# A change to a kernel

A Trainium2 kernel in raw Bass. Each change is traced through the code before it is run; then its result is given, and at the end why.

## The inputs

From the reference program:

~~~python
D_MODEL = 1024
BATCH = 1
SEQ = 512
DEPTH = 2
CHUNK = 64
EPS = 1e-6
ROPE_THETA = 10000.0
A_WIDTH = 512
A_GROUPS = 4
A_GROUP_DIM = A_WIDTH // A_GROUPS
A_BLOCK = 128
B_HEADS = 4
B_HEAD_DIM = 128
B_WIDTH = B_HEADS * B_HEAD_DIM
IDX_HEADS = 8
IDX_DIM = 64
TOPK_MAX = 256
Q_BLOCK = 128
SPLIT_SIZES = (A_WIDTH, A_WIDTH, A_WIDTH,
               B_WIDTH, B_WIDTH, B_WIDTH, B_WIDTH,
               IDX_HEADS * IDX_DIM, IDX_DIM, IDX_HEADS,
               D_MODEL, D_MODEL)
IN_WIDTH = sum(SPLIT_SIZES)
kernel_name = "hybrid_gmlp_dsa_gated_trunk"
_drawn_inputs = setup_inputs
def setup_inputs(seed: int = 0) -> dict:
    key = jax.random.key(seed)
    ks = jax.random.split(key, 16)
    f32 = jnp.float32
    nrm = lambda k, shape, scale: jax.random.normal(k, shape, f32) * scale
    return {
        "x": jax.random.normal(ks[0], (BATCH, SEQ, D_MODEL), f32),
        "norm_g": 1.0 + nrm(ks[1], (DEPTH, D_MODEL), 0.02),
        "w_in": nrm(ks[2], (DEPTH, D_MODEL, IN_WIDTH), D_MODEL ** -0.5),
        "gate_b": nrm(ks[3], (DEPTH, 2, D_MODEL), 0.02),
        "a_ln_g": 1.0 + nrm(ks[4], (DEPTH, A_WIDTH), 0.02),
        "a_ln_b": nrm(ks[5], (DEPTH, A_WIDTH), 0.02),
        "a_ws": nrm(ks[6], (DEPTH, A_GROUPS, A_BLOCK, A_BLOCK), A_BLOCK ** -0.5),
        "a_bs": 1.0 + nrm(ks[7], (DEPTH, A_GROUPS, A_BLOCK), 0.02),
        "q_norm_g": 1.0 + nrm(ks[8], (DEPTH, B_HEAD_DIM), 0.02),
        "k_norm_g": 1.0 + nrm(ks[9], (DEPTH, B_HEAD_DIM), 0.02),
        "w_oa": nrm(ks[10], (DEPTH, A_WIDTH, D_MODEL), A_WIDTH ** -0.5),
        "w_ob": nrm(ks[11], (DEPTH, B_WIDTH, D_MODEL), B_WIDTH ** -0.5),
        "w_out": nrm(ks[12], (DEPTH, D_MODEL, D_MODEL), D_MODEL ** -0.5),
    }
def setup_inputs(seed=0):
    import zlib
    import numpy as np
    out = dict(_drawn_inputs(seed))
    spreads = {}
    factors = {'norm_g': 3.473,
     'gate_b': 8.0,
     'a_ln_g': 8.0,
     'a_ln_b': 8.0,
     'a_bs': 8.0,
     'q_norm_g': 8.0,
     'k_norm_g': 8.0}
    for name, (base, spread) in spreads.items():
        noise = np.random.default_rng([zlib.crc32(name.encode()), seed]).standard_normal(out[name].shape)
        drawn = base * np.exp(spread * noise) if base else spread * noise
        out[name] = __import__('jax').numpy.asarray(drawn.astype(out[name].dtype))
    for name, factor in factors.items():
        out[name] = (out[name] * factor).astype(out[name].dtype)
    return out
~~~

## The kernel

This version passes the check below. Parts that the changes do not touch are left out, as marked.

~~~python
from contextlib import ExitStack
import concourse.bass as bass
import numpy as np
from concourse import mybir
from concourse.alu_op_type import AluOpType as ALU
F32 = mybir.dt.float32
F32R = mybir.dt.float32r
ACT = mybir.ActivationFunctionType
AX = mybir.AxisListType
P = 128
DEPTH, SEQ, D = 2, 512, 1024
CHUNK = 64
EPS = 1e-6
ROPE_THETA = 10000.0
A_WIDTH, A_GROUPS = 512, 4
HEADS, DH = 4, 128
IH, ID = 8, 64
# ... lines 18 to 22 left out
TILES = SEQ // P
ORDER = [1, 0, 3, 2]
assert TOPK >= P
KD = D // P
W512 = 512
SMALL = ID + IH
INDEX = IH * ID + SMALL
ROT_I = (IH + 1) * ID
# ... lines 31 to 34 left out
SILU_HALF = 0.5
GROUPS = [
# ... lines 37 to 41 left out
    ("gb", "w_in", COL["gb"], 4), ("gb", "w_in", COL["gb"] + W512, 4),
# ... lines 43 to 45 left out
N_PARAMS = 5
TOKEN_MAJOR = {"iq", "k", "q", "vb", "va", "out"}
FIRST_JOB = np.cumsum([0] + [g[3] for g in GROUPS]).tolist()
# ... lines 49 to 55 stand in the diff
W_ADDS = {"s5", "s3", "s4", "a22"}
W_HOME = {"a11": (0, 0), "a12": (0, 1), "s5": (1, 0), "s6": (1, 1), "s3": (0, 0), "s4": (1, 0), "a22": (1, 1)}
SUM_BANK = {"a11": (2, 1), "a12": (7, 3), "s5": (5, 6), "s6": (5, 6), "s3": (2, 1), "s4": (2, 1), "a22": (2, 1)}
OPENS = {"a11", "a12", "s5"}
GOES_TO = {"a11": (0, 0, 1), "a12": (0, 0, 1), "s5": (1, 1, -1), "s6": (0, 1, -1), "s3": (0, 1, -1), "s4": (1, 1, -1),
           "a22": (1, 0, 1)}
HALF_K = KD // 2
# ... lines 63 to 70 stand in the diff
    jobs_of(n) for n in ("iq", "k", "q", "vb", "va", "u", "zb", "za", "ga", "oa", "gb", "ob", "out"))
PLAIN = JOB_OUT[0]
BANK_USES = [sum(n % GBANKS == b for n in range(PLAIN)) + (b > 0) for b in range(GBANKS)]
def job_of(name, pos):
    return PLAIN + 2 * PRODUCTS.index(name) + pos
# ... lines 76 to 85 left out
IDX_STEPS = [(b, h) for b in range(1, TILES) for h in range(IH)]
# ... lines 87 to 89 left out
AFTER_MIX = {JOB_ZB[3]: [0, 1], JOB_ZA[0]: [2, 3]}
ATT_STEPS = [(h, b) for b in range(TILES) for h in range(HEADS)]
_slots = list(range(JOB_ZA[2], JOB_GA[-1] + 1)) + JOB_OA[1::2] + JOB_GB
# ... lines 93 to 99 stand in the diff
              23: [(2, 1), (3, 2)], 28: [(3, 2)], 29: [(3, 1)], **{s: [(3, 1)] for s in range(32, 43)}}
class Signal:
    def __init__(self, ctx, nc, name, per_layer, seeded=True):
        self.sem, self.per = ctx.enter_context(nc.semaphore(name)), per_layer
        self.seeded = seeded
    def at(self, layer, n):
        return layer * self.per + (self.per if self.seeded else 0) + n
class Steps:
    def __init__(self, ctx, nc, name):
        self.sem, self.n, self.waited = ctx.enter_context(nc.semaphore(name)), 0, 0
    def link(self, engine, instruction):
        self.mark(instruction)
        self.join(engine)
# ... lines 113 to 123 left out
def trunk(nc, x, norm_g, w_in, gate_b, a_ln_g, a_ln_b, a_ws, a_bs, q_norm_g, k_norm_g, w_oa, w_ob, w_out,
          ident, rope_cs, out):
    ctx = ExitStack()
    with ctx:
        def sb(name, shape, dt=F32, keep=ctx):
            return keep.enter_context(nc.sbuf_tensor(name, shape, dt))
        w_hi1 = sb("w_hi1", [P, KD, W512], F32R)
        with ExitStack() as early:
            index_hi = sb("index_hi", [P, KD, INDEX], F32R, keep=early)
            s_raw = sb("s_raw", [P, KD, SMALL], keep=early)
        w_hi0 = sb("w_hi0", [P, KD, W512], F32R)
        with ExitStack() as early:
            v_a = sb("v_a", [P, TILES, A_WIDTH], keep=early)
            with ExitStack() as inner:
                u_a = sb("u_a", [P, A_GROUPS, SEQ], keep=inner)
# ... lines 139 to 145 left out
        with ExitStack() as early:
            x_sb = sb("x_sb", [P, TILES, D], keep=early)
# ... lines 148 to 150 left out
        h_hi = sb("h_hi", [P, KD, SEQ], F32R)
        h_lo = sb("h_lo", [P, KD, SEQ], F32R)
        w_lo1 = sb("w_lo1", [P, KD, W512], F32R)
        with ExitStack() as early:
            index_lo = sb("index_lo", [P, KD, INDEX], F32R, keep=early)
        w_lo0 = sb("w_lo0", [P, KD, W512], F32R)
        with ExitStack() as early:
            q_t = sb("q_t", [P, HEADS, SEQ], keep=early)
            with ExitStack() as inner:
                k_t = sb("k_t", [P, HEADS, SEQ], keep=inner)
            with ExitStack() as inner:
                xn = sb("xn", [P, 2, D], keep=inner)
# ... lines 163 to 169 stand in the diff
            ws_raw = sb("ws_raw", [P, A_GROUPS, P], keep=early)
            ws_t = sb("ws_t", [P, A_GROUPS, P], keep=early)
            kg_bc = sb("kg_bc", [P, DH], keep=early)
            qg_bc = sb("qg_bc", [P, DH], keep=early)
        with ExitStack() as early:
            ya_hi = sb("ya_hi", [P, A_GROUPS, SEQ], F32R, keep=early)
            ya_lo = sb("ya_lo", [P, A_GROUPS, SEQ], F32R, keep=early)
        g_b = sb("g_b", [P, KD, SEQ])
        with ExitStack() as early:
            stage = sb("stage", [P, 2, ROT_I + IH], keep=early)
# ... lines 180 to 190 stand in the diff
        cq, sq, ci, si = (rope[:, :, a:b] for a, b in
                          ((0, DH // 2), (DH // 2, DH), (DH, DH + ID // 2), (DH + ID // 2, DH + ID)))
# ... lines 193 to 209 left out
        bank = [ctx.enter_context(nc.psum_tensor(f"bank{i}", [P, W512], F32)) for i in range(8)]
        def sig(name, per, seeded=True):
            return Signal(ctx, nc, name, per, seeded)
        s_x0 = [ctx.enter_context(nc.semaphore(f"x_in{t}")) for t in range(TILES)]
        s_small_in = sig("small_weights_in", 16, False)
        s_norm0 = ctx.enter_context(nc.semaphore("first_norm_in"))
        s_norm = ctx.enter_context(nc.semaphore("second_norm_in"))
# ... lines 217 to 219 left out
        s_wraw = [ctx.enter_context(nc.semaphore(f"weights_raw{i}")) for i in range(RAW)]
        s_wadd = [ctx.enter_context(nc.semaphore(f"weights_added{i}")) for i in range(RAW)]
        s_whi = sig("weights_hi", UNITS)
        s_wlo = sig("weights_lo", UNITS)
# ... lines 224 to 229 stand in the diff
        s_xt = sig("x_transposed", 2 * TILES)
        s_hhi = sig("h_hi_written", 2 * TILES)
        s_hlo = sig("h_lo_written", 2 * TILES)
        s_job = sig("job_done", NJOBS)
# ... lines 234 to 238 left out
        s_rinv = sig("heads_rstd", 2 * TILES)
        s_rot = sig("tile_rotated", 3 * TILES)
        s_rott = sig("rotated_transposed", 3 * TILES)
        s_rotc = sig("rotated_copied", 3 * TILES)
        s_ilo = sig("index_lo_written", TILES)
        s_idxp = sig("index_logits", len(IDX_STEPS))
        s_relu = sig("index_relu", len(IDX_STEPS))
        s_idx = sig("index_added", len(IDX_STEPS))
# ... lines 247 to 250 left out
        s_wsz = sig("ws_masked", 1)
        s_lnv = sig("ln_variance", 1)
        s_lnstd = sig("ln_std", 1)
        s_ln = sig("ln_applied", TILES)
        s_mix = sig("mixed", A_GROUPS)
        s_um = sig("u_times_mixed", A_GROUPS)
        s_tanh = sig("tanh_half_z", 8)
        s_zused = sig("tanh_half_z_used", 8)
        s_ya = sig("ya_ready", A_GROUPS)
        s_yahi = sig("ya_hi_written", A_GROUPS)
        s_yalo = sig("ya_lo_written", A_GROUPS)
        s_ga = sig("gate_a", KD)
        s_gb = sig("gate_b", KD)
        s_ma = sig("branch_a_gated", KD)
        s_sum = sig("branches_added", KD)
        s_mhi = sig("merged_pair_hi", KD // 2)
        s_mlo = sig("merged_pair_lo", KD // 2)
        s_bhi = sig("merged_bottom_hi", 1)
        s_blo = sig("merged_bottom_lo", 1)
        s_qk = sig("scores", len(ATT_STEPS))
        s_max = sig("score_max", len(ATT_STEPS))
        s_exp = sig("exponentials", len(ATT_STEPS))
        s_prob = sig("probs_scaled", len(ATT_STEPS))
# ... lines 274 to 276 left out
        s_yb = sig("yb_ready", TILES)
        s_ybhi = sig("yb_hi_written", HEADS)
        s_yblo = sig("yb_lo_written", HEADS)
        s_xback = sig("x_reloaded", 16, False)
        s_res = sig("residual_added", len(JOB_OUT))
        s_s5 = sig("s5_pair_made", HALF_K // 2)
        s_s5hi = sig("s5_pair_hi_written", HALF_K // 2)
        s_s5lo = sig("s5_pair_lo_written", HALF_K // 2)
        s_s6 = sig("s6_s3_made", 1)
        s_s4 = sig("s4_made", 1)
        s_shi3 = sig("s6_s3_s4_hi_written", 3)
        s_slo3 = sig("s6_s3_s4_lo_written", 3)
# ... lines 289 to 291 left out
        s_eye = ctx.enter_context(nc.semaphore("identity_in"))
        vec = Steps(ctx, nc, "vector_steps")
        act_ = Steps(ctx, nc, "scalar_steps")
        poo = Steps(ctx, nc, "gpsimd_steps")
        def seed(engine, *signals):
            for s in signals:
                engine.sem_inc(s.sem, s.per)
# ... lines 299 to 306 left out
        def slot_free(layer, g):
            if g >= 2:
                return s_job.at(layer, FIRST_JOB[g - 1])
            return s_job.at(layer, (job_of("s3", 1) + 1 if g == 0 else NJOBS) - NJOBS)
# ... lines 311 to 325 left out
        def out_home(name):
            region, upper = W_HOME[name]
            k = slice(HALF_K * upper, HALF_K * upper + HALF_K)
            return ((w_hi1, w_lo1) if region else (w_hi0, w_lo0)), k
        def home(layer, u):
            if u < OUT_U:
                g, qt = divmod(u, NQ)
# ... lines 333 to 336 left out
            used = dict(a11=FIRST_JOB[OUT_G - 1], a12=FIRST_JOB[OUT_G - 1], s5=PLAIN, s6=PLAIN, s3=job_of("a11", 1) + 1,
                        s4=job_of("s5", 1) + 1, a22=job_of("s6", 1) + 1)[name]
# ... lines 339 to 341 left out
        def top(tile, k=slice(0, HALF_K)):
            return tile[:, k, 0:SEQ // 2]
        def bottom(tile, k=slice(0, HALF_K)):
            return tile[:, k, SEQ // 2:SEQ]
        def left_operand(name):
            upper = slice(HALF_K, KD)
            return {"a11": (top(h_hi), top(h_lo)), "a12": (top(h_hi, upper), top(h_lo, upper)),
                    "a22": (bottom(h_hi, upper), bottom(h_lo, upper)), "s5": (bottom(h_hi), bottom(h_lo)),
# ... lines 350 to 363 stand in the diff
        def _(sp):
            def x_in(i):
                t = ORDER[i]
                sp.dma_start(x_sb[:, t, :], x[t * P:(t + 1) * P, :]).then_inc(s_x0[i], 16)
            x_in(0)
            for layer in range(DEPTH):
                for u in range(UNITS):
                    g, qt = divmod(u, NQ)
# ... lines 372 to 381 left out
                    else:
                        name, matrix, col, _ = GROUPS[g]
                        src = dict(w_in=w_in, w_oa=w_oa, w_ob=w_ob)[matrix][layer:layer + 1]
# ... lines 385 to 399 left out
        def _(pool):
# ... lines 401 to 404 left out
            for layer in range(DEPTH):
# ... lines 406 to 437 left out
                for n in range(2 * TILES):
# ... lines 439 to 444 left out
                    nc.gpsimd.tensor_tensor(tile, tile, g_bc[:].unsqueeze(1).to_broadcast([P, HEADS, DH]),
                                            ALU.mult).then_inc(s_xg.sem, 1)
                    pool.wait_ge(s_xg.sem, s_xg.at(layer, n + 1))
                    times_cos(TILES + n, stage[:, (TILES + n) % 2, 0:HEADS * DH], HEADS, DH, cq[:, n % TILES])
                    if n == 0:
                        pool.dma_start(stash[:, 2:4], x_sb[:, 2:4]).then_inc(s_stash2.sem, 16)
                    if n < N_PARAMS:
                        dst, src = parameters[n]
                        pool.dma_start(dst[:], src).then_inc(s_par.sem, 16)
                pool.wait_ge(s_yblo.sem, s_yblo.at(layer, HEADS))
# ... lines 455 to 468 stand in the diff
                        pool.dma_start(w_raw[:, slot], out_weights(layer, u), accum_op=ALU.add) \
                            .then_inc(s_wadd[slot], 16)
                poo.end_layer(pool)
# ... lines 472 to 478 stand in the diff
                    pe.wait_ge(s_hlo.sem, s_hlo.at(layer, 2 * (t - 1)))
                for half in range(2):
                    dst = bank[3 + 2 * (t % 2) + half]
                    for k in range(4):
                        kk = 4 * half + k
                        last = nc.tensor.transpose(dst[:, k * P:(k + 1) * P], xn[:, t % 2, kk * P:(kk + 1) * P], eye[:])
                    last.then_inc(s_xt.sem, 1)
            def transpose_rotated(layer, n):
                pe.wait_ge(s_rot.sem, s_rot.at(layer, n + 1))
                if n == 0:
                    pe.wait_ge(s_hlo.sem, s_hlo.at(layer, 2 * TILES))
# ... lines 490 to 592 left out
            def job(layer, g, j):
# ... lines 594 to 623 left out
            def index_job(layer, t):
# ... lines 625 to 631 left out
                if ORDER[t] == 0:
                    for k in range(KD):
                        if k % (KD // 2) == 0:
                            pe.wait_ge(s_hlo.sem, s_hlo.at(layer, 2 * t + k // (KD // 2) + 1))
                        if k == KD // 2 and t + 1 < TILES:
                            transpose_x(layer, t + 1)
                        last = products(bank[t % GBANKS], IH * ID, k, SMALL)
                    last.then_inc(s_job.sem, 1)
                    return
                for ks in ((range(KD // 2), range(KD // 2, KD)) if t == 0 else (range(KD),)):
# ... lines 642 to 648 stand in the diff
                        products(bank[t % GBANKS], 0, k)
                    if t == 0:
                        pe.wait_ge(s_slo.sem, s_slo.at(layer, 1))
                    pe.wait_ge(s_small.sem, s_small.at(layer, t))
                    for k in ks:
                        if t == 2 and k == KD // 2:
# ... lines 655 to 669 stand in the diff
                            out_job(layer, n)
                        else:
                            job(layer, g, j)
# ... lines 673 to 683 left out
                            mix(layer, group)
                        if n in AFTER_ATT:
# ... lines 686 to 695 stand in the diff
                sem, value = landed(layer, u)
                act.wait_ge(sem, value)
                act.wait_ge(s_job.sem, free)
                nc.scalar.activation(hi, w_raw[:, raw_slot(layer, u)], ACT.Copy).then_inc(s_whi.sem, 1)
            def merged_hi(layer, pair):
                act.wait_ge(s_sum.sem, s_sum.at(layer, 2 * pair + 2))
                k = slice(2 * pair, 2 * pair + 2)
                nc.scalar.activation(top(h_hi, k), top(g_b, k), ACT.Copy, scale=0.5).then_inc(s_mhi.sem, 1)
            def bottom_hi(layer):
                k = slice(HALF_K, KD)
                act.wait_ge(s_sum.sem, s_sum.at(layer, KD))
                nc.scalar.activation(bottom(h_hi, k), bottom(g_b, k), ACT.Copy, scale=0.5).then_inc(s_bhi.sem, 1)
# ... lines 708 to 714 stand in the diff
                    act.wait_ge(s_job.sem, s_job.at(layer, JOB_OB[-1] + 1))
                if name == "s4":
                    act.wait_ge(s_s4.sem, s_s4.at(layer, 1))
                nc.scalar.activation(left_operand(name)[0], raw_sum(name), ACT.Copy,
                                     scale=-0.5 if name == "s3" else 0.5).then_inc(s_shi3.sem, 1)
            def root(layer, dst, src, scale=1.0):
                return nc.scalar.activation(dst, src, ACT.Sqrt, bias=eps[:], scale=scale)
            def head_std(layer, n, src):
                c = HEADS * n
                for h in range(HEADS):
                    act_.mark(nc.scalar.activation(bank[7][:, h * DH:(h + 1) * DH], src[:, h * DH:(h + 1) * DH], ACT.Square,
                                                   scale=DH ** -0.5, accum_out=ms[:, c + h:c + h + 1]))
                act_.join(act)
                act_.mark(root(layer, std[:, c:c + HEADS], ms[:, c:c + HEADS]))
            def evacuate(layer, n):
                src, free = bank[n % GBANKS], s_free[n % GBANKS]
# ... lines 731 to 813 left out
            def beside(layer, n):
# ... lines 815 to 832 left out
                if n in AFTER_ATT:
# ... lines 834 to 841 left out
                    if i < len(ATT_STEPS):
                        w = P * (ATT_STEPS[i][1] + 1)
                        act.wait_ge(s_max.sem, s_max.at(layer, i + 1))
# ... lines 845 to 849 left out
                for h in SPLIT_YB.get(n, []):
                    act.wait_ge(s_yb.sem, s_yb.at(layer, TILES))
                    nc.scalar.activation(yb_hi[:, h], z_b[:, h], ACT.Copy).then_inc(s_ybhi.sem, 1)
                if n in JOB_OB:
                    d = n - JOB_OB[0]
                    if d == 0:
# ... lines 856 to 872 stand in the diff
                act.wait_ge(s_res.sem, s_res.at(layer, TILE_DONE[ORDER[t]] - len(JOB_OUT)))
# ... lines 874 to 880 stand in the diff
                used = job_of("s3", 1) if ORDER[t] < TILES // 2 else JOB_OUT[-1]
                act.wait_ge(s_job.sem, s_job.at(layer, used + 1 - NJOBS))
                for half in range(2):
                    act.wait_ge(s_xt.sem, s_xt.at(layer, 2 * t + half + 1))
# ... lines 885 to 890 stand in the diff
                if layer == 0:
                    rounded(layer, 0)
# ... lines 893 to 908 stand in the diff
                    if AFTER_QI.get(n) == 0:
                        rotated_copied(layer, n)
# ... lines 911 to 914 left out
                    if layer + 1 < DEPTH:
                        if n == JOB_OUT[9]:
                            nc.scalar.preload_act_table(ACT.Sqrt)
# ... lines 918 to 943 stand in the diff
                (hi, lo), _ = home(layer, u)
                nc.vector.tensor_tensor(lo, w_raw[:, raw_slot(layer, u)], hi.bitcast(F32), ALU.subtract) \
                    .then_inc(s_wlo.sem, 1)
            def rotate(layer, n, dst, tile, heads, dim, sin):
                w, half = heads * dim, dim // 2
                src = tile[:, 0:w].rearrange("p (h d) -> p h d", h=heads)
# ... lines 950 to 1013 left out
            def attention_max(layer, i):
# ... lines 1015 to 1023 left out
                nc.vector.tensor_scalar(neg_max[:, i:i + 1], row_max[:, i:i + 1], -ATT_SCALE, None,
                                        ALU.mult).then_inc(s_max.sem, 1)
            def merged_lo(layer, pair):
                k = slice(2 * pair, 2 * pair + 2)
                dve.wait_ge(s_mhi.sem, s_mhi.at(layer, pair + 1))
                nc.vector.scalar_tensor_tensor(top(h_lo, k), top(g_b, k), 0.5, top(h_hi, k).bitcast(F32),
                                               ALU.mult, ALU.subtract).then_inc(s_mlo.sem, 1)
            def bottom_lo(layer):
                k = slice(HALF_K, KD)
                dve.wait_ge(s_bhi.sem, s_bhi.at(layer, 1))
# ... lines 1034 to 1058 stand in the diff
                dve.wait_ge(s_shi3.sem, s_shi3.at(layer, SUMS.index(name) + 1))
                nc.vector.scalar_tensor_tensor(lo, raw_sum(name), -0.5 if name == "s3" else 0.5, hi.bitcast(F32),
                                               ALU.mult, ALU.subtract).then_inc(s_slo3.sem, 1)
            def evacuate(layer, n):
                src, free = bank[n % GBANKS], s_free[n % GBANKS]
                if n in JOB_K or n in JOB_Q:
# ... lines 1065 to 1067 left out
                    nc.vector.reciprocal(rstd[:, c:c + HEADS], std[:, c:c + HEADS]).then_inc(s_rinv.sem, 1)
                elif n in JOB_VA:
# ... lines 1070 to 1075 left out
                    else:
                        vec.link(dve, op)
                        dve.sem_inc(s_lnv.sem, 1)
                elif n in JOB_ZB:
# ... lines 1080 to 1083 left out
                    vec.link(dve, nc.vector.scalar_tensor_tensor(z_b[:, c], t_half[:, c % 2], 1.0, src[:],
                                                                 ALU.add, ALU.mult))
                    dve.sem_inc(free.sem, 1)
                    dve.sem_inc(s_zused.sem, 1)
# ... lines 1088 to 1098 stand in the diff
                    d = n - JOB_OA[0]
                    dve.wait_ge(s_job.sem, s_job.at(layer, n + 1))
                    dve.wait_ge(s_ga.sem, s_ga.at(layer, d + 1))
                    vec.link(dve, nc.vector.scalar_tensor_tensor(g_a[:, d], g_a[:, d], 1.0, src[:], ALU.add, ALU.mult))
                    dve.sem_inc(free.sem, 1)
                    dve.sem_inc(s_ma.sem, 1)
                elif n in JOB_OB:
                    d = n - JOB_OB[0]
                    dve.wait_ge(s_job.sem, s_job.at(layer, n + 1))
                    dve.wait_ge(s_gb.sem, s_gb.at(layer, d + 1))
                    vec.link(dve, nc.vector.scalar_tensor_tensor(g_b[:, d], g_b[:, d], 1.0, src[:], ALU.add, ALU.mult))
                    dve.sem_inc(free.sem, 1)
# ... lines 1111 to 1122 stand in the diff
                    dve.wait_ge(s_job.sem, s_job.at(layer, n + 1))
                    if n == PLAIN:
                        dve.wait_ge(s_xback.sem, s_xback.at(layer, 16))
                    part = x_sb[:, t, half * W512:(half + 1) * W512]
                    b = SUM_BANK[name][pos]
                    if n - PLAIN >= 2:
                        dve.wait_ge(s_res.sem, s_res.at(layer, n - PLAIN - 1))
                    nc.vector.tensor_tensor(part, part, bank[b][:], ALU.add if sign > 0 else ALU.subtract) \
                        .then_inc(s_res.sem, 1)
                    if name == "a22":
                        dve.wait_ge(s_res.sem, s_res.at(layer, n - PLAIN + 1))
# ... lines 1134 to 1140 left out
            def beside(layer, n):
                for i in AFTER_IDX.get(n, []):
                    index_add(layer, i)
                if n == JOB_VB[0]:
                    nc.vector.memset(ws_t[CHUNK:P, :, 0:CHUNK], 0.0).then_inc(s_wsz.sem, 1)
                    dve.wait_ge(s_par.sem, s_par.at(layer, 16 * N_PARAMS))
                    nc.vector.tensor_scalar(gate_half[:], gate_raw[:], 0.5, None, ALU.mult).then_inc(s_ghalf.sem, 1)
                if n == JOB_ZB[0]:
                    dve.wait_ge(s_par.sem, s_par.at(layer, 16 * N_PARAMS))
                    dve.wait_ge(s_lnstd.sem, s_lnstd.at(layer, 1))
                    vec.link(dve, nc.vector.reciprocal(ln_rstd[:], ln_std[:]))
                for t in LN_TILES.get(n, []):
                    ln_apply(layer, t)
                for g in AFTER_MIX.get(n, []):
# ... lines 1155 to 1164 stand in the diff
                    dve.wait_ge(s_yahi.sem, s_yahi.at(layer, c + 1))
                    nc.vector.tensor_tensor(ya_lo[:, c], u_a[:, c], ya_hi[:, c].bitcast(F32), ALU.subtract) \
                        .then_inc(s_yalo.sem, 1)
                if n in AFTER_ATT:
# ... lines 1169 to 1171 left out
                    if i >= 2 and ATT_STEPS[i - 2][0] == HEADS - 1:
# ... lines 1173 to 1175 left out
                        nc.vector.scalar_tensor_tensor(y, y, SILU_HALF, bank[7][:].rearrange("p (h q) -> p h q", h=HEADS),
                                                       ALU.mult, ALU.mult).then_inc(s_yb.sem, 1)
# ... lines 1178 to 1183 left out
            def x_normalised(layer, t):
# ... lines 1185 to 1189 left out
                nc.vector.scalar_tensor_tensor(xn[:, t % 2], x_sb[:, ORDER[t]], rstd[:, c:c + 1], norm_bc[:],
                                               ALU.mult, ALU.mult).then_inc(s_xn.sem, 1)
            def h_remainder(layer, t):
                for half in range(2):
                    dve.wait_ge(s_hhi.sem, s_hhi.at(layer, 2 * t + half + 1))
                    dst = slice(4 * half, 4 * half + 4), slice(ORDER[t] * P, (ORDER[t] + 1) * P)
                    nc.vector.tensor_tensor(h_lo[:, dst[0], dst[1]],
                                            bank[3 + 2 * (t % 2) + half][:].rearrange("p (c q) -> p c q", c=4),
                                            h_hi[:, dst[0], dst[1]].bitcast(F32), ALU.subtract) \
                        .then_inc(s_hlo.sem, 1)
# ... lines 1200 to 1218 stand in the diff
                        for _ in range(count):
# ... lines 1220 to 1260 stand in the diff
                    beside(layer, n)
                    if n >= min(AFTER_ATT):
                        topk(n)
                assert all(v == ROUNDS for v in done.values())
                vec.end_layer(dve)
# ... lines 1266 to 1271 left out
def kernel(x, norm_g, w_in, gate_b, a_ln_g, a_ln_b, a_ws, a_bs, q_norm_g, k_norm_g, w_oa, w_ob, w_out):
# ... lines 1273 to 1275 left out
    norm_g = np.broadcast_to(np.asarray(norm_g)[:, None, :], (DEPTH, P, D))
# ... lines 1277 to 1287 left out
~~~

## The check

Each version is built for the chip and then run in the instruction-level simulator with its race detector on. The run must end, and the outputs must be finite and agree with the reference within bounds. A version can fail by a data race, a semaphore race, a deadlock, NaN or inf, wrong values, a read of memory that it has not written, or a refusal by the build. The simulator fills memory that was never written with NaN and refuses most reads of bytes that still belong to an earlier tile.

## Change 1, to the kernel above

~~~diff
--- before.py
+++ after.py
@@ -49,7 +49,7 @@
 NJOBS = FIRST_JOB[-1]
 NQ = 4
 RAW = 4
-WARM_UP = 20
+WARM_UP = 18
 GBANKS = 3
 PRODUCTS = ["a11", "a12", "s5", "s6", "s3", "s4", "a22"]
 W_BLOCK = {"a11": (0, 0), "a12": (1, 0), "s5": (0, 1), "s6": (1, 1), "s3": (1, 1), "s4": (0, 1), "a22": (1, 0)}
@@ -63,8 +63,7 @@
 OUT_G = len(GROUPS) - 1
 OUT_U = OUT_G * NQ
 UNITS = OUT_U + 2 * len(PRODUCTS)
-LATE_UNITS = [0, 1, 3, 4, 5, 6, 7, 8, 9, 10]
-S6_JOB, S3_JOB, S4_JOB, BOTTOM_JOB = 3, 5, 7, 8
+LATE_UNITS = dict(scalar=[-1, 0, 1, 1, 4, 5, 6, 7, 9, 9], vector=[-1, 1, 2, 3, 5, 6, 7, 8, 9, 10])
 def jobs_of(name):
     return [FIRST_JOB[g] + j for g in range(len(GROUPS)) if GROUPS[g][0] == name for j in range(GROUPS[g][3])]
 JOB_IQ, JOB_K, JOB_Q, JOB_VB, JOB_VA, JOB_U, JOB_ZB, JOB_ZA, JOB_GA, JOB_OA, JOB_GB, JOB_OB, JOB_OUT = (
@@ -93,7 +92,7 @@
 AFTER_ATT = {_slots[i]: i for i in range(len(ATT_STEPS) + 2)}
 SPLIT_YB = {JOB_GB[4]: [0, 1], JOB_GB[5]: [2], JOB_GB[6]: [3]}
 assert min(SPLIT_YB) > max(AFTER_ATT)
-X_AFTER = {2: [1], 3: [2], 4: [3]}
+X_AFTER = {2: [1], 4: [2], 5: [3]}
 ROUNDS = TOPK // 8
 TOPK_SLOTS = {10: [(1, 1)], 11: [(1, 1)], 12: [(1, 2)], 13: [(1, 2)], 14: [(1, 2)], 15: [(1, 3)], 16: [(1, 3)],
               17: [(1, 2)], 18: [(2, 3)], 19: [(2, 3)], 20: [(2, 3)], 21: [(2, 3)], 22: [(2, 3)],
@@ -163,7 +162,6 @@
         yb_lo = sb("yb_lo", [P, HEADS, SEQ], F32R)
         yb_hi = sb("yb_hi", [P, HEADS, SEQ], F32R)
         with ExitStack() as early:
-            norm_bc = sb("norm_bc", [P, D], keep=early)
             lng_bc = sb("lng_bc", [P, A_WIDTH], keep=early)
             lnb_bc = sb("lnb_bc", [P, A_WIDTH], keep=early)
             bs_bc = sb("bs_bc", [P, A_GROUPS, P], keep=early)
@@ -180,11 +178,13 @@
             rope_a = sb("rope_a", [P, ROT_I], keep=early)
             rope_b = sb("rope_b", [P, ROT_I], keep=early)
         t_half = sb("t_half", [P, 2, SEQ])
-        silu_z = sb("silu_z", [P, SEQ])
-        um = sb("um", [P, (2 * (ROT_I + IH) + 2 * ROT_I) - 3 * SEQ])
+        silu_um = sb("silu_um", [P, (2 * (ROT_I + IH) + 2 * ROT_I) - 2 * SEQ])
+        silu_z, um = silu_um[:, 0:SEQ], silu_um[:, SEQ:2 * SEQ]
         rot = sb("rot", [P, ROT_I + ID])
         probs = sb("probs", [P, 2, SEQ])
         probs_t = sb("probs_t", [P, SEQ])
+        with ExitStack() as early:
+            norm_bc = sb("norm_bc", [P, D], keep=early)
         score = sb("score", [P, sum(P * (b + 1) for b in range(1, TILES))])
         eye = sb("eye", [P, P])
         rope = sb("rope", [P, TILES, DH + ID])
@@ -224,6 +224,7 @@
         s_shi = sig("small_weights_hi", 1)
         s_slo = sig("small_weights_lo", 1)
         s_init = ctx.enter_context(nc.semaphore("tiles_initialised"))
+        s_zero = ctx.enter_context(nc.semaphore("zero_tile_written"))
         s_ghalf = sig("gate_bias_halved", 1)
         s_xstd = sig("x_std", TILES)
         s_xn = sig("x_normalised", TILES)
@@ -350,14 +351,15 @@
                     "s6": (small_view(yb_hi, 0), small_view(yb_lo, 0)),
                     "s3": (small_view(yb_hi, 1), small_view(yb_lo, 1)),
                     "s4": (s4_hl[:, 0], s4_hl[:, 1])}[name]
-        s4_raw = t_half[:].rearrange("p a (b q) -> p (a b) q", b=2)
+        s5_s4_raw = t_half[:].rearrange("p a (b q) -> p (a b) q", b=2)
+        s3_raw = silu_um[:, 0:2 * SEQ].rearrange("p (k q) -> p k q", k=HALF_K)
         SUMS = ["s6", "s3", "s4"]
         def raw_sum(name):
-            return {"s6": top(g_b, slice(HALF_K, KD)), "s3": top(g_b), "s4": s4_raw}[name]
+            return {"s6": top(g_b, slice(HALF_K, KD)), "s3": s3_raw, "s4": s5_s4_raw}[name]
         def quarters_in(j, engine):
             g = next(i for i in range(len(GROUPS)) if FIRST_JOB[i] <= j < FIRST_JOB[i + 1])
             if g == OUT_G:
-                return [OUT_U + 4 + i for i, job in enumerate(LATE_UNITS) if job == j - PLAIN]
+                return [OUT_U + 4 + i for i, job in enumerate(LATE_UNITS[engine]) if job == j - PLAIN]
             slots = [0, 1, 2, 2] if GROUPS[g][3] == NQ else dict(scalar=[0, 1, 2, 3], vector=[1, 2, 4, 5])[engine]
             return [NQ * (g + 1) + qt for qt in range(NQ) if slots[qt] == j - FIRST_JOB[g]]
         @block.sync
@@ -455,14 +457,12 @@
                 pool.wait_ge(s_stash.sem, s_stash.at(layer, 16))
                 pool.wait_ge(s_stash2.sem, s_stash2.at(layer, 16))
                 pool.dma_start(x_sb[:], out.rearrange("(t p) d -> p t d", p=P)).then_inc(s_xback.sem, 16)
+                if layer + 1 < DEPTH:
+                    pool.dma_start(norm_bc[:], norm_g[layer + 1]).then_inc(s_norm, 16)
                 for u in range(OUT_U, UNITS):
                     if u == OUT_U + 8 and layer + 1 < DEPTH:
                         pool.wait_ge(s_sum.sem, s_sum.at(layer, KD))
                         small_weights(layer + 1)
-                    if u == UNITS - 2 and layer + 1 < DEPTH:
-                        pool.wait_ge(s_s5lo.sem, s_s5lo.at(layer, HALF_K // 2))
-                        pool.wait_ge(s_slo3.sem, s_slo3.at(layer, 2))
-                        pool.dma_start(norm_bc[:], norm_g[layer + 1]).then_inc(s_norm, 16)
                     if unit_adds(u):
                         slot = raw_slot(layer, u)
                         pool.wait_ge(s_wlo.sem, s_wlo.at(layer, u - RAW + 1))
@@ -472,7 +472,6 @@
         @block.tensor
         def _(pe):
             seed(pe, s_job, s_xt, s_rott, s_idxp, s_wst, s_mix, s_qk, s_pt, s_pv)
-            pe.wait_ge(s_eye, 16)
             def transpose_x(layer, t):
                 pe.wait_ge(s_xn.sem, s_xn.at(layer, t + 1))
                 if t >= 2:
@@ -642,7 +641,7 @@
                     for k in ks:
                         if k % (KD // 2) == 0:
                             pe.wait_ge(s_hlo.sem, s_hlo.at(layer, 2 * t + k // (KD // 2) + 1))
-                        if k == KD // 2 and t + 1 < TILES and (t or not layer):
+                        if k == KD // 2 and t + 1 < TILES:
                             transpose_x(layer, t + 1)
                         if t == 0 and k % 2 == 0:
                             pe.wait_ge(s_wlo.sem, s_wlo.at(layer, k // 2 + 1))
@@ -655,15 +654,17 @@
                             transpose_rotated(layer, 0)
                         last = products(bank[7], half, k)
                 last.then_inc(s_job.sem, 1)
+            pe.wait_ge(s_zero, 1)
             for _ in range(WARM_UP):
-                nc.tensor.transpose(bank[6][:, 0:P], eye[:], eye[:])
+                nc.tensor.matmul(bank[6][:, 0:P], probs_t[:, 0:P], probs_t[:, 0:P], start=True, stop=True)
+            pe.wait_ge(s_eye, 16)
             transpose_x(0, 0)
             for layer in range(DEPTH):
                 for g in range(len(GROUPS)):
                     for j in range(GROUPS[g][3]):
                         n = FIRST_JOB[g] + j
-                        if n >= NJOBS - 2 and layer + 1 < DEPTH:
-                            transpose_x(layer + 1, n - NJOBS + 2)
+                        if n == NJOBS - 2 and layer + 1 < DEPTH:
+                            transpose_x(layer + 1, 0)
                         if g == 0:
                             index_job(layer, j)
                         elif g == OUT_G:
@@ -686,10 +687,10 @@
                             attend(layer, AFTER_ATT[n])
         @block.scalar
         def _(act):
+            act.dma_start(eye[:], ident).then_inc(s_eye, 16)
+            act.dma_start(norm_bc[:], norm_g[0]).then_inc(s_norm0, 16)
             seed(act, s_whi, s_shi, s_xstd, s_hhi, s_small, s_stage, s_rotc, s_relu, s_va, s_u, s_wsc,
                  s_lnstd, s_tanh, s_yahi, s_ga, s_gb, s_mhi, s_exp, s_ptc, s_ybhi, s_bhi, s_s5hi, s_shi3, *s_free)
-            act.dma_start(eye[:], ident).then_inc(s_eye, 16)
-            act.dma_start(norm_bc[:], norm_g[0]).then_inc(s_norm0, 16)
             nc.scalar.preload_act_table(ACT.Sqrt)
             def rounded(layer, u):
                 (hi, _), free = home(layer, u)
@@ -708,7 +709,7 @@
             def s5_rounded(layer, pair):
                 act.wait_ge(s_s5.sem, s_s5.at(layer, pair + 1))
                 k = slice(2 * pair, 2 * pair + 2)
-                nc.scalar.activation(bottom(h_hi, k), bottom(g_b, k), ACT.Copy, scale=0.5).then_inc(s_s5hi.sem, 1)
+                nc.scalar.activation(bottom(h_hi, k), s5_s4_raw[:, k], ACT.Copy, scale=0.5).then_inc(s_s5hi.sem, 1)
             def sum_rounded(layer, name):
                 if name == "s6":
                     act.wait_ge(s_s6.sem, s_s6.at(layer, 1))
@@ -856,17 +857,18 @@
                         act.wait_ge(s_job.sem, s_job.at(layer, JOB_GB[-1] + 1))
                     if d == KD - 1:
                         s5_rounded(layer, 0)
+                        rounded(layer, OUT_U + 4)
                     if d % 2:
                         merged_hi(layer, d // 2)
                     if d == KD - 1:
                         s5_rounded(layer, 1)
-                if n == JOB_OUT[S6_JOB] - 1:
+                if n == JOB_OUT[2]:
                     sum_rounded(layer, "s6")
-                if n == JOB_OUT[S3_JOB] - 1:
+                if n == JOB_OUT[3]:
                     sum_rounded(layer, "s3")
-                if n == JOB_OUT[S4_JOB] - 1:
+                if n == JOB_OUT[7]:
                     sum_rounded(layer, "s4")
-                if n == JOB_OUT[BOTTOM_JOB] - 1:
+                if n == JOB_OUT[8]:
                     bottom_hi(layer)
             def x_std(layer, t):
                 c = 2 * TILES * HEADS + t
@@ -874,7 +876,7 @@
                 act.wait_ge(s_x0[t], 16)
                 if t == 0:
                     act.wait_ge(s_max.sem, s_max.at(layer, 0))
-                act_.link(act, nc.scalar.activation(score[:, 0:D], x_sb[:, ORDER[t]], ACT.Square, scale=D ** -0.5,
+                act_.link(act, nc.scalar.activation(probs[:].rearrange("p a q -> p (a q)"), x_sb[:, ORDER[t]], ACT.Square, scale=D ** -0.5,
                                                     accum_out=ms[:, c:c + 1]))
                 root(layer, std[:, c:c + 1], ms[:, c:c + 1]).then_inc(s_xstd.sem, 1)
             def h_rounded(layer, t):
@@ -885,6 +887,10 @@
                     nc.scalar.activation(h_hi[:, 4 * half:4 * half + 4, ORDER[t] * P:(ORDER[t] + 1) * P],
                                          bank[3 + 2 * (t % 2) + half][:].rearrange("p (c q) -> p c q", c=4),
                                          ACT.Copy).then_inc(s_hhi.sem, 1)
+            def small_rounded(layer):
+                act.wait_ge(s_small_in.sem, s_small_in.at(layer, 16))
+                act.wait_ge(s_job.sem, slot_free(layer, 0))
+                nc.scalar.activation(index_hi[:, :, W512:INDEX], s_raw[:], ACT.Copy).then_inc(s_shi.sem, 1)
             act.wait_ge(s_init, 1)
             x_std(0, 0)
             for layer in range(DEPTH):
@@ -893,16 +899,16 @@
                     h_rounded(layer, 0)
                     rounded(layer, 1)
                     x_std(layer, 1)
-                act.wait_ge(s_small_in.sem, s_small_in.at(layer, 16))
-                nc.scalar.activation(index_hi[:, :, W512:INDEX], s_raw[:], ACT.Copy).then_inc(s_shi.sem, 1)
                 if layer == 0:
+                    small_rounded(layer)
                     rounded(layer, 2)
-                x_std(layer, 2)
-                if layer == 0:
-                    rounded(layer, 3)
+                    x_std(layer, 2)
+                rounded(layer, 3)
+                if layer:
+                    x_std(layer, 2)
                 x_std(layer, 3)
                 for n in range(NJOBS):
-                    if n + 1 < TILES and (n or not layer):
+                    if n + 1 < TILES:
                         h_rounded(layer, n + 1)
                     for u in quarters_in(n, "scalar"):
                         rounded(layer, u)
@@ -918,26 +924,26 @@
                             x_std(layer + 1, 0)
                         if n == JOB_OUT[10]:
                             x_std(layer + 1, 1)
+                        if n == JOB_OUT[11]:
                             rounded(layer + 1, 0)
-                        if n == JOB_OUT[11]:
-                            rounded(layer + 1, 1)
                         if n == JOB_OUT[12]:
                             h_rounded(layer + 1, 0)
+                            rounded(layer + 1, 1)
+                        if n == JOB_OUT[13]:
+                            small_rounded(layer + 1)
                             rounded(layer + 1, 2)
-                        if n == JOB_OUT[13]:
-                            h_rounded(layer + 1, 1)
-                            rounded(layer + 1, 3)
                 act_.end_layer(act)
         @block.vector
         def _(dve):
-            seed(dve, s_wlo, s_slo, s_ilo, s_ghalf, s_xn, s_hlo, s_rinv, s_rot, s_idx, s_wsz, s_lnv, s_ln, s_um, s_zused,
-                 s_ya, s_yalo, s_ma, s_sum, s_mlo, s_max, s_prob, s_yb, s_yblo, s_res, s_blo, s_s5, s_s5lo, s_s6, s_s4, s_slo3)
+            nc.vector.memset(probs_t[:, 0:P], 0.0).then_inc(s_zero, 1)
             vec.mark(nc.vector.memset(diag[:], 0.0))
             vec.join(dve)
             vec.mark(nc.vector.memset(diag[0:CHUNK, CHUNK:P], FILL))
             vec.mark(nc.vector.memset(eps[:], EPS))
             vec.join(dve)
             dve.sem_inc(s_init, 1)
+            seed(dve, s_wlo, s_slo, s_ilo, s_ghalf, s_xn, s_hlo, s_rinv, s_rot, s_idx, s_wsz, s_lnv, s_ln, s_um, s_zused,
+                 s_ya, s_yalo, s_ma, s_sum, s_mlo, s_max, s_prob, s_yb, s_yblo, s_res, s_blo, s_s5, s_s5lo, s_s6, s_s4, s_slo3)
             vec.end_layer(dve)
             def remainder(layer, u):
                 dve.wait_ge(s_whi.sem, s_whi.at(layer, u + 1))
@@ -1034,25 +1040,25 @@
                 nc.vector.scalar_tensor_tensor(bottom(h_lo, k), bottom(g_b, k), 0.5, bottom(h_hi, k).bitcast(F32),
                                                ALU.mult, ALU.subtract).then_inc(s_blo.sem, 1)
             def s4_sum(layer):
-                dve.wait_ge(s_sum.sem, s_sum.at(layer, HALF_K))
-                nc.vector.tensor_tensor(s4_raw, top(g_b), bottom(g_b), ALU.subtract).then_inc(s_s4.sem, 1)
+                dve.wait_ge(s_s6.sem, s_s6.at(layer, 1))
+                dve.wait_ge(s_s5lo.sem, s_s5lo.at(layer, HALF_K // 2))
+                nc.vector.tensor_tensor(s5_s4_raw, top(g_b), bottom(g_b), ALU.subtract).then_inc(s_s4.sem, 1)
             def s5_sum(layer, pair):
                 k, d = (slice(first + 2 * pair, first + 2 * pair + 2) for first in (0, HALF_K))
-                dve.wait_ge(s_s4.sem, s_s4.at(layer, 1))
                 dve.wait_ge(s_sum.sem, s_sum.at(layer, HALF_K + 2 * pair + 2))
-                nc.vector.tensor_tensor(bottom(g_b, k), bottom(g_b, d), bottom(g_b, k), ALU.subtract) \
+                nc.vector.tensor_tensor(s5_s4_raw[:, k], bottom(g_b, d), bottom(g_b, k), ALU.subtract) \
                     .then_inc(s_s5.sem, 1)
             def s3_s6_sums(layer):
                 upper = slice(HALF_K, KD)
                 dve.wait_ge(s_s5.sem, s_s5.at(layer, HALF_K // 2))
                 dve.wait_ge(s_mlo.sem, s_mlo.at(layer, KD // 2))
-                vec.link(dve, nc.vector.tensor_tensor(top(g_b), bottom(g_b), top(g_b), ALU.add))
-                nc.vector.tensor_tensor(top(g_b, upper), top(g_b), top(g_b, upper), ALU.subtract) \
+                vec.link(dve, nc.vector.tensor_tensor(s3_raw, s5_s4_raw, top(g_b), ALU.add))
+                nc.vector.tensor_tensor(top(g_b, upper), s3_raw, top(g_b, upper), ALU.subtract) \
                     .then_inc(s_s6.sem, 1)
             def s5_remainder(layer, pair):
                 k = slice(2 * pair, 2 * pair + 2)
                 dve.wait_ge(s_s5hi.sem, s_s5hi.at(layer, pair + 1))
-                nc.vector.scalar_tensor_tensor(bottom(h_lo, k), bottom(g_b, k), 0.5, bottom(h_hi, k).bitcast(F32),
+                nc.vector.scalar_tensor_tensor(bottom(h_lo, k), s5_s4_raw[:, k], 0.5, bottom(h_hi, k).bitcast(F32),
                                                ALU.mult, ALU.subtract).then_inc(s_s5lo.sem, 1)
             def sum_remainder(layer, name):
                 hi, lo = left_operand(name)
@@ -1088,11 +1094,11 @@
                 elif n in JOB_ZA:
                     c = n - JOB_ZA[0]
                     dve.wait_ge(s_tanh.sem, s_tanh.at(layer, 4 + c + 1))
-                    vec.link(dve, nc.vector.scalar_tensor_tensor(silu_z[:], t_half[:, c % 2], 1.0, src[:],
+                    vec.link(dve, nc.vector.scalar_tensor_tensor(silu_z, t_half[:, c % 2], 1.0, src[:],
                                                                  ALU.add, ALU.mult))
                     dve.sem_inc(free.sem, 1)
                     dve.sem_inc(s_zused.sem, 1)
-                    vec.link(dve, nc.vector.scalar_tensor_tensor(u_a[:, c], silu_z[:], SILU_HALF, u_a[:, c],
+                    vec.link(dve, nc.vector.scalar_tensor_tensor(u_a[:, c], silu_z, SILU_HALF, u_a[:, c],
                                                                  ALU.mult, ALU.mult))
                     dve.sem_inc(s_ya.sem, 1)
                 elif n in JOB_OA:
@@ -1111,12 +1117,11 @@
                     nc.vector.tensor_tensor(g_b[:, d], g_b[:, d], g_a[:, d], ALU.add).then_inc(s_sum.sem, 1)
                     if d >= 2 and d % 2 == 0:
                         merged_lo(layer, d // 2 - 1)
-                    if d == HALF_K - 1:
-                        s4_sum(layer)
                     if d == KD - 2:
                         s5_sum(layer, 0)
                     if d == KD - 1:
                         s5_sum(layer, 1)
+                        remainder(layer, OUT_U + 4)
                         merged_lo(layer, KD // 2 - 1)
                 elif n in JOB_OUT:
                     name, pos, t, half, sign = tiles_of_job(n)
@@ -1155,10 +1160,10 @@
                     dve.wait_ge(s_mix.sem, s_mix.at(layer, g + 1))
                     dve.wait_ge(s_u.sem, s_u.at(layer, TILES))
                     m = bank[3 + g][:].rearrange("p (n i) -> p n i", n=TILES)
-                    biased = um[:, 0:SEQ].rearrange("p (n i) -> p n i", n=TILES)
+                    biased = um.rearrange("p (n i) -> p n i", n=TILES)
                     vec.link(dve, nc.vector.tensor_tensor(biased, m, bs_bc[:, g].unsqueeze(1).to_broadcast([P, TILES, P]),
                                                           ALU.add))
-                    vec.link(dve, nc.vector.tensor_tensor(u_a[:, g], um[:, 0:SEQ], u_a[:, g], ALU.mult))
+                    vec.link(dve, nc.vector.tensor_tensor(u_a[:, g], um, u_a[:, g], ALU.mult))
                     dve.sem_inc(s_um.sem, 1)
                 if n - 1 in JOB_ZA:
                     c = n - 1 - JOB_ZA[0]
@@ -1200,19 +1205,21 @@
             def first_tile(layer):
                 dve.wait_ge(s_norm if layer else s_norm0, 16)
                 x_normalised(layer, 0)
+            def small_remainder(layer):
+                dve.wait_ge(s_shi.sem, s_shi.at(layer, 1))
+                nc.vector.tensor_tensor(index_lo[:, :, W512:INDEX], s_raw[:], index_hi[:, :, W512:INDEX].bitcast(F32),
+                                        ALU.subtract).then_inc(s_slo.sem, 1)
             first_tile(0)
             for layer in range(DEPTH):
                 if layer == 0:
                     remainder(layer, 0)
                     h_remainder(layer, 0)
                     remainder(layer, 1)
-                dve.wait_ge(s_shi.sem, s_shi.at(layer, 1))
-                nc.vector.tensor_tensor(index_lo[:, :, W512:INDEX], s_raw[:], index_hi[:, :, W512:INDEX].bitcast(F32),
-                                        ALU.subtract).then_inc(s_slo.sem, 1)
                 if layer == 0:
+                    small_remainder(layer)
                     x_normalised(layer, 1)
-                    for qt in range(2, NQ):
-                        remainder(layer, qt)
+                    remainder(layer, 2)
+                remainder(layer, 3)
                 done = {b: 0 for b in range(1, TILES)}
                 def topk(n):
                     for b, count in TOPK_SLOTS.get(n, []):
@@ -1220,41 +1227,42 @@
                             topk_round(b, done[b])
                             done[b] += 1
                 for n in range(NJOBS):
-                    if n + 1 < TILES and (n or not layer):
+                    if n + 1 < TILES:
                         h_remainder(layer, n + 1)
                     if n + 2 < TILES:
                         x_normalised(layer, n + 2)
                     if n - 1 in AFTER_QI:
                         index_remainder(layer, AFTER_QI[n - 1])
+                    if n == JOB_OUT[2]:
+                        s3_s6_sums(layer)
+                    if n == JOB_OUT[7]:
+                        s4_sum(layer)
+                    if n == JOB_OUT[10] and layer + 1 < DEPTH:
+                        first_tile(layer + 1)
                     for u in quarters_in(n, "vector"):
                         remainder(layer, u)
                     if n in JOB_OUT[:2]:
                         s5_remainder(layer, n - JOB_OUT[0])
-                    if n == JOB_OUT[2]:
-                        s3_s6_sums(layer)
-                    if n == JOB_OUT[S6_JOB]:
+                    if n == JOB_OUT[3]:
                         sum_remainder(layer, "s6")
-                    if n == JOB_OUT[S3_JOB]:
+                    if n == JOB_OUT[5]:
                         sum_remainder(layer, "s3")
-                    if n == JOB_OUT[S4_JOB]:
+                    if n == JOB_OUT[8]:
                         sum_remainder(layer, "s4")
-                    if n == JOB_OUT[BOTTOM_JOB]:
+                    if n == JOB_OUT[9]:
                         bottom_lo(layer)
                     if n >= 1 and n - 1 in JOB_IQ + JOB_K + JOB_Q:
                         rotated(layer, n - 1)
                     if layer + 1 < DEPTH:
-                        if n == JOB_OUT[10]:
-                            first_tile(layer + 1)
-                            remainder(layer + 1, 0)
                         if n == JOB_OUT[11]:
                             x_normalised(layer + 1, 1)
-                            remainder(layer + 1, 1)
+                            remainder(layer + 1, 0)
                         if n == JOB_OUT[12]:
                             h_remainder(layer + 1, 0)
+                            remainder(layer + 1, 1)
+                        if n == JOB_OUT[13]:
+                            small_remainder(layer + 1)
                             remainder(layer + 1, 2)
-                        if n == JOB_OUT[13]:
-                            h_remainder(layer + 1, 1)
-                            remainder(layer + 1, 3)
                     if n < min(AFTER_ATT):
                         topk(n)
                     evacuate(layer, n)
~~~

### Trace

1. Hunks in order.
- `WARM_UP` 20 to 18; `LATE_UNITS` becomes a list per engine; `X_AFTER` moves x tiles 2 and 3 to units 4 and 5.
- `norm_bc` leaves the parameter block and is laid under `score`.
- `silu_um` joins `silu_z` and `um`; new views `s5_s4_raw` (t_half) and `s3_raw` (silu_um).
- New semaphore `s_zero`; the Pool load of `norm_bc` moves ahead, and its waits on `s_s5lo` and `s_slo3` go.
- PE: warm-up matmuls on `probs_t` into bank 6, later `s_eye` wait, layer 1 tile 1 transposed inside index job 0.
- ACT: DMAs before seeds, unit +4 at JOB_OB[7], new slots for s3/s4/bottom, `x_std` scratch now `probs`, `small_rounded`.
- DVE: zero memset, seeds later, new sum homes and slots, `small_remainder`.

2. Sizes. `ROT_I` = 576, so `silu_um` is 2*584 + 1152 - 1024 = 1296 floats, the old 512 + 784. `s3_raw` takes 0:1024 as 4 x 256. `norm_bc` is 1024 floats, `score` 128*(2+3+4) = 1152, so it fits under it. The parameter block falls from 3840 to 2816 floats, under the 4096 of ya and `g_b`. No growth.

3. Does `norm_bc` under `score` lose data? In layer 0, `x_normalised(0,3)` is issued at n=1; score is filled by the `s_idx` steps on the same DVE, later. Layer 1's DMA stands after `pool.wait_ge(s_yblo.sem, s_yblo.at(layer, HEADS))`. `s_yblo` is a DVE signal from SPLIT_YB, and `assert min(SPLIT_YB) > max(AFTER_ATT)` puts it behind all attention; topk also ran on DVE before. The Trainium skill's PSUM page calls the VectorE queue strict FIFO. The reader waits `s_norm`. ACT's old scratch write to score would have destroyed `norm_bc`, but it now goes to `probs`, 2*512 = 1024 floats.

4. May `x_std(1,0)` overwrite `probs` while PE still reads it? The PE transposes raise `s_pt`, and ACT signals `s_ptc` for the copies from those transposes; the exact wait is in left-out lines. Independently, `x_std` waits `s_res` of layer 0, which follows out jobs issued on PE after attention, and the TensorE page gives matmuls completing in program order. Exp of layer 1 is later on ACT itself. Closed.

5. The parameter block shifted by 1024 floats: lng is on ya_hi[0], lnb [1], bs [2], ws_raw [3], ws_t on ya_lo[0], kg/qg on ya_lo[1].
   - ya_hi[2] is written after `s_ya` 3, from JOB_ZA[2]; bs_bc was last read at JOB_ZA[0] (`AFTER_MIX`).
   - ya_lo[0] is written at JOB_ZA[1]; DVE waited `s_mix` for group 3 at JOB_ZA[0], so PE is done with ws_t.

6. Parameters also lie on `g_b`. kg/qg sit on g_b[:,5,0:256], where s6 is kept; formerly g_b[:,7,0:256], also s6. Did the removed `s_slo3` wait protect an early kg load in layer 1? The load's line is left out. Even the earliest place follows Pool's add of unit +13, which waits `s_wlo` through unit +9. DVE makes +9 at JOB_OUT[6], after `sum_remainder(layer, "s6")` at [3], itself after ACT's read. The other parameters load in the n loop, after layer 1 rotations whose jobs needed DVE's h_lo. That holds.

7. Algebra of the sums. s5 = bottom upper - bottom lower, now in t_half, with `g_b` left whole. s3 = s5 + top lower; s6 = s3 - top upper, written over top upper after `s_mlo` 4. s4 = top lower - bottom lower, still original. Values are the old ones. t_half is overwritten by s4 after `s_s6` (s3 has read s5) and `s_s5lo` 2, which followed `s_s5hi`. ACT's s3 read follows its `s_s6` wait for s6. Stage writes of layer 1 over both views follow jobs that depend on later DVE work.

8. Late units. Unit +4 is absent from the lists (-1) and done at JOB_OB[7] by both engines, behind +3 at JOB_OB[6].
   - ACT: +5 at 0; +6, +7 at 1; +8 at 4; +9 at 5; +10 at 6; +11 at 7; +12, +13 at 9. DVE: 1, 2, 3, 5, 6, 7, 8, 9, 10. Each unit appears once and in order, ACT no later than DVE.
   - Homes: +4 waits PLAIN jobs, all issued by PE; +8 PLAIN+2; +10 PLAIN+6; +12 PLAIN+8. Every such job precedes in PE order and needs no DVE step at or after the waiting one.
   - Consumers: s5 job 4, s6 job 6, s3 job 8, s4 job 10, a22 job 12; last remainders come at DVE 1, 3, 6, 8, 10, before those evacuations.

9. Cycle among sums? s6: DVE 2 makes it, ACT 2 rounds, DVE 3 subtracts. s3: ACT 3, DVE 5. s4: DVE 7 makes it ahead of its quarters, ACT 7 rounds, DVE 8 subtracts; job 10 waits for that. Bottom: ACT 8, DVE 9. At JOB_OB[7], ACT's `rounded(+4)` needs `s_s5` 1 (JOB_OB[6]) and the add DMA; Pool reaches `s_sum` KD only at +8, and DVE raises it before `remainder(+4)`. No cycle.

10. Turn of the layer. DVE [10] `first_tile(1)` needs ACT [9]'s `x_std`, hence top residuals; s3 jobs 8 and 9 are the last for the top rows and are evacuated by DVE 9. `transpose_x(1,0)` at NJOBS-2 writes banks 3 and 4; bank 3 held a12 (job 3), drained. ACT and DVE 12 round it. Tile 1 goes into banks 5 and 6 inside index job 0, needing `s_xn` 2 from DVE [11]; s5/s6 banks were drained by 7. `h_rounded(1,1)` then runs at n=0, restored on both engines.

11. `small_rounded(1)` writes index_hi over w_hi0. `slot_free(1,0)` waits s3's second job, job 9, w_hi0's last reader in `W_HOME`. In layer 0 the value is PLAIN+10, met by the NJOBS seed. `small_remainder` follows `s_shi`. PE asks `s_slo` only after job 13, so ACT and DVE [13] reach it. Unit 3 of layer 1 is rounded at the layer's start, then subtracted; PE asks for it at k=6.

12. Start-up. `memset(probs_t[:, 0:P], 0.0)` raises `s_zero`, PE waits before its matmuls: written SBUF operands, PSUM output of 128 columns. `s_eye` is awaited before real transposes. ACT's first seeded wait merely waits for DVE's later seed. SP's unit 4 needs remainder 0 and unit 5 remainder 1; both precede any need of x tiles 2 and 3 (ACT rounds 0 and 1 before `x_std(0,2)`). No deadlock.

13. Weighing. The riskiest new access is the early `norm_bc` DMA over `score`; the `s_yblo` wait closes it. Next is the lost `s_slo3` wait, closed by `s_wlo` order. No fault was found; a left-out line reading the moved buffers remains the residue. The forecast is a pass.

Verdict before the run: it passes the check (chance of passing: 84 in 100).

### Result

The version passed the check. It also gave the right result on a Trainium2 chip.

## Why change 1 passed

A near version failed with a data race:

~~~text
RaceCondition: Single-core race (core 0)
WRITE(norm_bc) without proper synchronization with prior op READ(yb_lo) which is PE instruction #1589, but this WRITE is only synchronized with PE instructions through #1558. The current op is SDMA packets on SWDGE queue 0 (qPoolDynamic) engines 0,1,2,3,4,5,6,7,8,9,10,11,12,13,14,15 (#12 on engine 0).
Prior Instruction I-2404 :  PE Matmult wait:S[yb_lo_written]>=7 out=[dt.float32@bank2_set:[[512, 128], [1, 512]]] in=[dt.float32r@yb_lo_set+1024:[[2048, 128], [1, 512]], dt.float32r@w_hi1_set+2048:[[4096, 128], [1, 128]]] start_tensor_calc=False stop_tensor_calc=False tile_size=(128, 128) tile_position=(0, 0) 
[cut]
~~~

From that version to this one:

~~~diff
--- before.py
+++ after.py
@@ -160,7 +160,4 @@
             with ExitStack() as inner:
                 xn = sb("xn", [P, 2, D], keep=inner)
-        with ExitStack() as early:
-            sb("behind_index_lo", [P, D], keep=early)
-            norm_bc = sb("norm_bc", [P, D], keep=early)
         yb_lo = sb("yb_lo", [P, HEADS, SEQ], F32R)
         yb_hi = sb("yb_hi", [P, HEADS, SEQ], F32R)
@@ -187,4 +184,6 @@
         probs = sb("probs", [P, 2, SEQ])
         probs_t = sb("probs_t", [P, SEQ])
+        with ExitStack() as early:
+            norm_bc = sb("norm_bc", [P, D], keep=early)
         score = sb("score", [P, sum(P * (b + 1) for b in range(1, TILES))])
         eye = sb("eye", [P, P])
@@ -878,5 +877,5 @@
                 if t == 0:
                     act.wait_ge(s_max.sem, s_max.at(layer, 0))
-                act_.link(act, nc.scalar.activation(score[:, 0:D], x_sb[:, ORDER[t]], ACT.Square, scale=D ** -0.5,
+                act_.link(act, nc.scalar.activation(probs[:].rearrange("p a q -> p (a q)"), x_sb[:, ORDER[t]], ACT.Square, scale=D ** -0.5,
                                                     accum_out=ms[:, c:c + 1]))
                 root(layer, std[:, c:c + 1], ms[:, c:c + 1]).then_inc(s_xstd.sem, 1)
~~~

The riskiest edit is the early reload of `norm_bc`, which now follows only `pool.wait_ge(s_yblo.sem, s_yblo.at(layer, HEADS))` and the stash waits. That wait says that DVE has written all four heads of `yb_lo`; it says nothing about PE having read them.

In the near version a pad of `D` = 1024 floats put `norm_bc` on floats 1024 to 2047 of `yb_lo`, heads 2 and 3. The message names the pair: the write of `norm_bc` on the Pool queue, and a PE matmul that reads `yb_lo_set+1024`. PE was ordered only through #1558, and the read is #1589. That matmul waits for `yb_lo_written` >= 7, which is `s_yblo.at(0, 3)`, so it is a layer 0 read of head 2.

This version lays `norm_bc` at the start of `score`: 1024 of its 1152 floats. The index and attention work that uses `score` comes before `s_yblo`, as `assert min(SPLIT_YB) > max(AFTER_ATT)` shows, so the same wait now covers the old users. The `x_std` scratch had to leave `score[:, 0:D]` for `probs`, or it would overwrite the gain just loaded. The rule comes from the code and the message: when a DMA overwrites bytes that other engines use, a wait must cover their last use of those bytes.

The trace in hindsight. The forecast was right. One detail of step 8 is false: unit +3 is not made at `JOB_OB[6]`. The line of the ob group is left out, but the message pairs head 2 of `yb_lo` with `w_hi1_set+2048`, which is 1024 weight columns per head, so all eight ob jobs form one group. Then `slots` is the `dict(scalar=[0, 1, 2, 3], vector=[1, 2, 4, 5])` row, and ACT makes +3 at `JOB_OB[3]` and DVE at `JOB_OB[5]`. Unit +4 at `JOB_OB[7]` still comes behind it, so the conclusion of step 8 stands.

Step 3 decided it: it placed the `norm_bc` load behind `s_yblo`, tied that to the assert, and saw that the scratch write "would have destroyed `norm_bc`". Recounted: 1024 of 1152 floats under `score`, 1296 = 512 + 784 for `silu_um`, and unit +13 waiting through unit +9, which DVE makes at `JOB_OUT[6]`.

Steps 3, 4, 6 and 12 rest partly on left-out lines: the readers of `score`, the wait on `s_pt`, the line of the kg load, and the use of `X_AFTER`. The result settles these doubts for the simulator's run, and the chip gave the right result as well.

To carry over. When a reload is moved ahead and its buffer is laid over another, check that its remaining wait covers the last reader of those bytes on every engine; a semaphore that counts writes to a tile does not show that PE has read it. Check also that scratch writes to the shared bytes have moved away.
